# A change to a kernel

A Trainium2 kernel in Tile. Each change is traced through the code before it is run; then its result is given, and at the end why.

## The inputs

From the reference program:

~~~python
D_MODEL = 1024
BATCH = 1
SEQ = 256
DEPTH = 2
BLOCK_Q = 128
DIFF_HEADS = 4
DIFF_QK_DIM = 32
DIFF_V_DIM = 64
FOX_HEADS = 6
FOX_HEAD_DIM = 64
MLA_HEADS = 6
MLA_Q_RANK = 256
MLA_KV_RANK = 128
MLA_NOPE_DIM = 64
MLA_ROPE_DIM = 32
MLA_V_DIM = 64
ROPE_THETA = 10000.0
REL_BUCKETS = 32
REL_MAX_DIST = 128
DIFF_WIDTH = DIFF_HEADS * DIFF_V_DIM
FOX_WIDTH = FOX_HEADS * FOX_HEAD_DIM
MLA_WIDTH = MLA_HEADS * MLA_V_DIM
MIX_WIDTH = DIFF_WIDTH + FOX_WIDTH + MLA_WIDTH
IN_SIZES = (
    DIFF_HEADS * 2 * DIFF_QK_DIM,
    DIFF_HEADS * 2 * DIFF_QK_DIM,
    DIFF_WIDTH,
    FOX_WIDTH,
    FOX_WIDTH,
    FOX_WIDTH,
    FOX_HEADS,
    MLA_Q_RANK,
    MLA_KV_RANK,
    MLA_ROPE_DIM,
)
IN_WIDTH = sum(IN_SIZES)
IN_OFFSETS = tuple(int(o) for o in np.cumsum(IN_SIZES)[:-1])
D_FF_DENSE = 2816
N_EXPERTS = 8
TOP_K = 2
D_FF_EXPERT = 3584
N_DENSE = (DEPTH + 1) // 2
N_MOE = DEPTH // 2
NORM_EPS = 1e-6
kernel_name = "hymba_style_diff_fox_mla_moe_trunk"
~~~

The reference program's inputs, by name, type and shape:

~~~text
x: float32 [1, 256, 1024]
c: float32 [1, 1024]
w_ada: float32 [2, 1024, 6144]
b_ada: float32 [2, 6144]
attn_norm: float32 [2, 1024]
ffn_norm: float32 [2, 1024]
w_in: float32 [2, 1024, 2342]
b_forget: float32 [2, 6]
diff_lambda: float32 [2, 4, 32]
diff_subln: float32 [2, 64]
rel_bias: float32 [32, 4]
mla_q_norm: float32 [2, 256]
mla_kv_norm: float32 [2, 128]
w_uq: float32 [2, 256, 576]
w_ukv: float32 [2, 128, 768]
w_out: float32 [2, 1024, 1024]
ffn_w_gate: float32 [1, 1024, 2816]
ffn_w_up: float32 [1, 1024, 2816]
ffn_w_down: float32 [1, 2816, 1024]
router_w: float32 [1, 1024, 8]
moe_w_gate: float32 [1, 8, 1024, 3584]
moe_w_up: float32 [1, 8, 1024, 3584]
moe_w_down: float32 [1, 8, 3584, 1024]
final_norm: float32 [1024]
~~~

## The kernel

This version passes the check below. Parts that the changes do not touch are left out, as marked.

~~~python
import math
from contextlib import ExitStack, nullcontext
import concourse.bass as bass
import concourse.tile as tile
from concourse import mybir
from concourse._compat import with_exitstack
F32 = mybir.dt.float32
F32R = mybir.dt.float32r
BF = mybir.dt.bfloat16
I32 = mybir.dt.int32
AF = mybir.ActivationFunctionType
OP = mybir.AluOpType
AX = mybir.AxisListType
P = 128
D = 1024
KD = 8
S = 256
DEPTH = 2
EPS = 1e-6
FF = 2816
NE = 8
FE = 3584
NEG = -1e30
C_ID, C_ONE, C_GT, C_LT, C_IOTA, C_JLT, C_COS, C_SIN, C_MASK, C_N = 0, 128, 256, 384, 512, 640, 768, 832, 896, 1024
# ... lines 25 to 30 left out
):
    nc = tc.nc
    pe, act, dve, pool, sync = nc.tensor, nc.scalar, nc.vector, nc.gpsimd, nc.sync
    cpool = ctx.enter_context(tc.tile_pool(name="cpool", bufs=1))
    rawp = ctx.enter_context(tc.tile_pool(name="rawp", bufs=5))
    smp = ctx.enter_context(tc.tile_pool(name="smp", bufs=4))
    gfp = ctx.enter_context(tc.tile_pool(name="gfp", bufs=1))
    wkp = ctx.enter_context(tc.tile_pool(name="wkp", bufs=2))
    bigp = ctx.enter_context(tc.tile_pool(name="bigp", bufs=1))
    dramp = ctx.enter_context(tc.tile_pool(name="dramp", bufs=1, space=bass.MemoryType.DRAM))
    pmm = ctx.enter_context(tc.tile_pool(name="pmm", bufs=2, space=bass.MemoryType.PSUM))
    ptp = ctx.enter_context(tc.tile_pool(name="ptp", bufs=2, space=bass.MemoryType.PSUM))
    st2 = ExitStack()
    pdn = st2.enter_context(tc.tile_pool(name="pdn", bufs=4, space=bass.MemoryType.PSUM))
    st0 = ExitStack()
    whp = st0.enter_context(tc.tile_pool(name="whp", bufs=4, side="right"))
    wlp = st0.enter_context(tc.tile_pool(name="wlp", bufs=4, side="right"))
    modp = st0.enter_context(tc.tile_pool(name="modp", bufs=1, side="right"))
    mixp = st0.enter_context(tc.tile_pool(name="mixp", bufs=1, side="right"))
    st1 = ExitStack()
    accp = st1.enter_context(tc.tile_pool(name="accp", bufs=1, side="right"))
    def mm_bank():
        return pmm.tile([P, 512], F32, tag="mm", name="mm")
    def tp_bank():
        return ptp.tile([P, 512], F32, tag="tp", name="tp")
    def dn_bank():
        return pdn.tile([P, 512], F32, tag="dn", name="dn")
    cst = cpool.tile([P, C_N], F32, name="cst")
    c8 = cpool.tile([KD, P], F32, name="c8")
    sync.dma_start(c8, c.rearrange("b (k p) -> (b k) p", p=P))
    sync.dma_start(cst[:, 0:2 * P], cst_d[:, 0:2 * P])
    X = cpool.tile([P, 2, D], F32, name="X")
    ident = cst[:, C_ID:C_ID + P]
# ... lines 64 to 67 left out
    ahead = cst[:, C_JLT:C_JLT + 128].rearrange("p (t e j) -> p t e j", t=2, e=8)
    cos2 = cst[:, C_COS:C_COS + 64].rearrange("p (t r) -> p t r", t=2)
    sin2 = cst[:, C_SIN:C_SIN + 64].rearrange("p (t r) -> p t r", t=2)
    onesr = cpool.tile([P, P], F32R, name="onesr")
    act.copy(onesr, ones)
    rows_d = dramp.tile([6, D], F32, name="rows_d")
    mhalf = cpool.tile([P, 16], F32, name="mhalf")
    pool.memset(mhalf, -0.5)
    raw_state = {"pools": [rawp], "i": 0}
    def raw_tile():
        if hook.get("small"):
            return rawf.tile([P, 1024], F32, tag="rawf", name="rawf")
        ps = raw_state["pools"]
        t = ps[raw_state["i"] % len(ps)].tile([P, 2048], F32, tag="raw", name="raw")
        raw_state["i"] += 1
        return t
    pre = []
    def load_w(src, a, n, ahead=False):
        if pre and not ahead and not hook.get("small"):
            offset, v = pre.pop(0)
            assert offset == src.offset
            return v
        t = raw_tile()
        v = t[:, :a * n].rearrange("p (a n) -> p a n", a=a)
        sync.dma_start(v, src)
        return v
    hook = {"tick": None, "pool": 192}
    marks = {}
    queue = []
    def after(order, e):
        return tc.issue_after(marks[order[e]]) if e in order else nullcontext()
    def split(raw, a, n):
        hi = whp.tile([P, 1024], F32R, tag="hi", name="hi")
        lo = wlp.tile([P, 1024], F32R, tag="lo", name="lo")
# ... lines 102 to 113 left out
    def halves(raws):
        for k0, src, a, n in raws:
            step = max(1, 1024 // n)
            rv = None if hook.get("small") else load_w(src, a, n)
            for i in range(0, a, step):
                m = min(step, a - i)
                hv, lv = split(load_w(src[:, i:i + m], m, n) if rv is None else rv[:, i:i + m], m, n)
                yield [(k0 + i + j, hv[:, j], lv[:, j]) for j in range(m)]
                if hook["tick"] and i == 0:
                    hook["tick"]()
    def mm3(ps, xh, xl, wh, wl, start, stop):
        pe.matmul(ps, xh, wh, start=start, stop=False)
        pe.matmul(ps, xl, wh, start=False, stop=False)
        pe.matmul(ps, xh, wl, start=False, stop=stop)
    def rsqrt_mean(ss, n, inv):
        v = smp.tile([P, 16], F32, tag="rs_v", name="rs_v")[:, :n]
        y = smp.tile([P, 16], F32, tag="rs_y", name="rs_y")[:, :n]
        pool.tensor_scalar(v, ss, inv, EPS, op0=OP.mult, op1=OP.add)
        pool.tensor_tensor(y, v, mhalf[:, :n], op=OP.pow)
        return y
    def rsqrt_sum(ss):
        v = smp.tile([P, 1], F32, tag="rq_v", name="rq_v")
        y = smp.tile([P, 1], F32, tag="rq_y", name="rq_y")
        pool.tensor_scalar(v, ss[:, 0:1], ss[:, 1:2], 1.0 / D, op0=OP.add, op1=OP.mult)
        marks["pool"] = pool.tensor_tensor(y, v, mhalf[:, :1], op=OP.pow).ins
        return y
    NS = 582
    sm_t = modp.tile([P, DEPTH, NS], F32, name="sm_t")
    lam_t = cpool.tile([P, DEPTH, 4], F32, name="lam_t")
    small = []
    def small_prep():
        sync.dma_start(sm_t.rearrange("p l n -> p (l n)"), small_d.to_broadcast([P, DEPTH * NS]))
        for l in range(DEPTH):
            lam = lam_t[:, l, 2:3]
            gsub = sm_t[:, l, 384:448]
            small.append((sm_t[:, l, 0:256], sm_t[:, l, 256:384], gsub, sm_t[:, l, 448:454], lam))
# ... lines 150 to 166 left out
    c_act = cpool.tile([P, KD], F32, name="c_act")
    dve.tensor_copy(c_act, cps[:, :KD])
    NAMES = ["sh_a", "G_a", "g_a", "sh_f", "G_f", "g_f"]
    mod = {}
    def bc_load(src, n):
        r = raw_tile()[:, :n]
        sync.dma_start(r, src.to_broadcast([P, n]))
        return r
    def row_tile(nm):
        if nm == "g_f":
            return gfp.tile([P, D], F32, tag="g_f", name=nm)
        return modp.tile([P, D], F32, tag=nm if nm[0] == "g" else nm[0], name=nm)
    def gain_row(l, nm):
        return bc_load((attn_norm if nm == "G_a" else ffn_norm)[l:l + 1, :], D)
    def mod_row(l, i, banks, gain=None):
        nm = NAMES[i]
        t = row_tile(nm)
        if nm[0] == "G" and gain is None:
            gain = gain_row(l, nm)
        for h in range(2):
            cs = slice(512 * h, 512 * h + 512)
            if gain is not None:
                dve.scalar_tensor_tensor(t[:, cs], banks[h], 1.0, gain[:, cs], op0=OP.add, op1=OP.mult)
            else:
                act.copy(t[:, cs], banks[h])
        mod[l, nm] = t
    def sum_rows(acc, exact=False):
        banks = []
# ... lines 195 to 205 left out
    def spill_row(l, i, acc, banks):
        gain = None
        if NAMES[i][0] == "G":
            gain = raw_tile()[0:1, :D]
            sync.dma_start(gain, ffn_norm[l:l + 1, :])
        for h in range(2):
            cs = slice(512 * h, 512 * h + 512)
            if gain is not None:
                dve.scalar_tensor_tensor(acc[0:1, cs], banks[h][0:1, :], 1.0, gain[:, cs], op0=OP.add, op1=OP.mult)
            else:
                act.copy(acc[0:1, cs], banks[h][0:1, :])
        act.dma_start(rows_d[i:i + 1, :], acc[0:1, :])
    def fetch_row(l, i):
        t = row_tile(NAMES[i])
        sync.dma_start(t, rows_d[i:i + 1, :].to_broadcast([P, D]))
        mod[l, NAMES[i]] = t
    def ada_acc(l, i):
        acc = accp.tile([P, D], F32, tag="acc", name="acc", bufs=2)
        pool.memset(acc, 0.0)
        sync.dma_start(acc[0:1, :], b_ada[l:l + 1, D * i:D * i + D])
        wv = w_ada[l].rearrange("(k p) n -> p k n", p=P)
        for k in range(0, KD, 2):
            raw = load_w(wv[:, k:k + 2, D * i:D * i + D], 2, D)
            for j in range(2):
                ck = c_act[:, k + j:k + j + 1]
                dve.scalar_tensor_tensor(acc, raw[:, j], ck, acc, op0=OP.mult, op1=OP.add)
            yield acc
    def ada_seq(todo, spill=()):
        wait = []
        def close():
            l0, i0, a0 = wait.pop(0)
            if (l0, i0) in spill:
                spill_row(l0, i0, a0, sum_rows(a0))
            else:
                mod_row(l0, i0, sum_rows(a0, not spill))
        for l, i in todo:
            for n, acc in enumerate(ada_acc(l, i)):
                if n == 1 and wait:
                    close()
                yield
            wait.append((l, i, acc))
        yield
        close()
    def run_all(g):
        r = None
        for r in g:
            pass
        return r
    class Norm:
        def __init__(self, sh, G):
            self.sh, self.G, self.late = sh, G, None
            self.h = [wkp.tile([P, D], F32, tag="h", name="h") for _ in range(2)]
            self.ss = [smp.tile([P, 2], F32, tag="ss", name="ss") for _ in range(2)]
# ... lines 259 to 273 left out
        def prescale(self):
            for t in range(2):
                for h in range(2):
                    cs = slice(512 * h, 512 * h + 512)
                    act.activation(self.h[t][:, cs], X[:, t, cs], AF.Square, accum_out=self.ss[t][:, h:h + 1])
                pool.tensor_scalar(self.ss[t][:, 0:1], self.ss[t][:, 0:1], D * EPS, None, op0=OP.add)
                r = rsqrt_sum(self.ss[t])
                act.activation(self.h[t], X[:, t], AF.Copy, scale=r)
        def finish_half(self, q):
            if q == 0:
                self.T = (bigp.tile([P, KD, S], F32R, tag="xT_hi", name="xT_hi"), bigp.tile([P, KD, S], F32R, tag="xT_lo", name="xT_lo"))
            cs = slice(512 * q, 512 * q + 512)
            pool.tensor_mul(self.h[1][:, cs], self.h[1][:, cs], self.G[:, cs])
            dve.tensor_mul(self.h[0][:, cs], self.h[0][:, cs], self.G[:, cs])
            e = dve.tensor_add(self.h[0][:, cs], self.h[0][:, cs], self.sh[:, cs]).ins
            self.turn(0, q)
            with tc.issue_after(e):
                dve.tensor_add(self.h[1][:, cs], self.h[1][:, cs], self.sh[:, cs])
            self.turn(1, q)
        def turn(self, t, q):
            b = tp_bank().rearrange("p (k n) -> p k n", k=4)
            for k in range(4):
                pe.transpose(b[:, k], self.h[t][:, 512 * q + k * P:512 * q + (k + 1) * P], ident)
            hv, lv = (self.T[i][:, 4 * q:4 * q + 4, t * P:(t + 1) * P] for i in range(2))
            marks["act"] = act.copy(hv, b).ins
            marks["dve"] = dve.tensor_sub(lv, b, hv).ins
        def finish(self, t):
            if t == 0:
                self.T = (bigp.tile([P, KD, S], F32R, tag="xT_hi", name="xT_hi"), bigp.tile([P, KD, S], F32R, tag="xT_lo", name="xT_lo"))
            h = self.h[t]
            if t == 1 and self.late:
                self.late()
            r = rsqrt_sum(self.ss[t])
            for q in range(2):
                cs = slice(512 * q, 512 * q + 512)
                dve.scalar_tensor_tensor(h[:, cs], h[:, cs], r, self.sh[:, cs], op0=OP.mult, op1=OP.add)
                self.turn(t, q)
        def finish_both(self):
            self.T = (bigp.tile([P, KD, S], F32R, tag="xT_hi", name="xT_hi"), bigp.tile([P, KD, S], F32R, tag="xT_lo", name="xT_lo"))
# ... lines 313 to 332 left out
    def gemm_part(banks, hT, raws, n, done, blk=1):
# ... lines 334 to 346 left out
    def gemm_group(hT, raws, n, blk=1):
        banks = [mm_bank() for _ in range(2)]
        gemm_part(banks, hT, raws, n, 0, blk)
        return banks
    def in_cols(l, c0, n):
        win = w_in[l].rearrange("(k p) n -> p k n", p=P)
        return [(4 * i, win[:, 4 * i:4 * i + 4, c0:c0 + n], 4, n) for i in range(2)]
    COLS_E, COLS_A = (1920, 422), (0, 512)
    BM = accp.tile([P, 4, 384], F32, name="BM")
    W = 4 * 384
    scr = dramp.tile([P, W], F32, name="scr")
    def bm_build():
        t = accp.tile([P, D], F32, tag="acc", name="oh", bufs=2)
        oh, rbb = t[0:33, 0:384], t[0:33, 512:1024].rearrange("p (h n) -> p h n", h=4)
        pool.dma_start(oh, oh_d)
        rb = smp.tile([33, 4], F32, name="rb", bufs=1)
        pool.dma_start(rb, rb_d)
        pool.tensor_copy(rbb, rb[:, :, None].to_broadcast([33, 4, P]))
        for h in range(4):
            b = tp_bank()
            pe.matmul(b[:, :384], rbb[:, h], oh, start=True, stop=True)
            act.copy(BM[:, h], b[:, :384])
    def bm_store():
        with tc.issue_after(marks["act"]):
            act.dma_start(scr, BM.rearrange("p h i -> p (h i)"))
    def bm_load():
        src = bass.AP(tensor=scr.tensor, offset=scr.offset + 127, ap=[[W - 1, P], [384, 4], [1, S]])
        sync.dma_start(BM[:, :, 0:S], src)
        pool.tensor_copy(BM[:, :, S:384], BM[:, :, P:S])
    def startup(nrm):
        brow = mixp.tile([1, D], F32, tag="mT_lo", name="brow")
        act.dma_start(brow, b_ada[0:1, 0:D])
        cb = mixp.tile([P, KD, P], F32, tag="mT_hi", name="cb")
        dve.tensor_copy(cb, c_act[:, :, None].to_broadcast([P, KD, P]))
        acc = modp.tile([P, D], F32, tag="ga", name="acc0")
        dve.memset(acc, 0.0)
        act.dma_start(acc[0:1, :], b_ada[0:1, D:2 * D])
        gain = accp.tile([P, D], F32, tag="acc", name="gain", bufs=2)
# ... lines 385 to 421 left out
    def mixer(l, hT, after_fox, after_E=None, begun=None):
        lam_init = 0.8 - 0.6 * math.exp(-0.3 * l)
        mT = (mixp.tile([P, KD, S], F32R, tag="mT_hi", name="mT_hi"), mixp.tile([P, KD, S], F32R, tag="mT_lo", name="mT_lo"))
        with ExitStack() as st:
            ap = st.enter_context(tc.tile_pool(name=f"att{l}", bufs=1, side="right"))
            pp = st.enter_context(tc.tile_pool(name=f"prob{l}", bufs=2, side="right"))
            def wcols(c0, n):
                return in_cols(l, c0, n)
            identb = ap.tile([P, P], BF, name="identb")
            pool.tensor_copy(identb, ident)
            maskb = ap.tile([P, P], BF, name="maskb")
            pool.tensor_copy(maskb, cst[:, C_MASK:C_MASK + P])
            gq, gkv, gsub, bfg, lam = small[l]
            def pair_T(nat, hd, h0):
                o = ap.tile([P, 4, S], F32, tag="qkT", name="qkT", bufs=2)
                for t in range(2):
                    tb = tp_bank().rearrange("p (k n) -> p k n", k=4)
                    for k in range(4):
                        pe.transpose(tb[:hd, k], nat[:, t, 6 * (k // 2) + h0 + k % 2, :], ident)
                    (act.copy if t else dve.tensor_copy)(o[:hd, :, t * P:(t + 1) * P], tb[:hd])
                return o
            def probs(l1, l0, scale, p=None):
                mx = smp.tile([P, 4], F32, tag="mx", name="mx")
# ... lines 445 to 447 left out
                if p is None:
                    p = pp.tile([P, 2, 384], F32, tag="p", name="p")
                rs = smp.tile([P, 4], F32, tag="rs", name="rs")
# ... lines 451 to 453 left out
                ri = smp.tile([P, 4], F32, tag="ri", name="ri")
                dve.reciprocal(ri, rs)
                return p, ri
            def transpose_p(p, eng):
                tb = tp_bank().rearrange("p (k n) -> p k n", k=4)
                for i in range(3):
                    pe.transpose(tb[:, i], p[:, i * P:(i + 1) * P], ident)
                pt = pp.tile([P, 3, P], F32, tag="pt", name="pt", bufs=2)
                (act.copy if eng or l == 0 else dve.tensor_copy)(pt, tb[:, 0:3])
                return pt
# ... lines 464 to 478 left out
            def pair_V(p, v, h0, chunk):
                pts = [transpose_p(p[:, j], j) for j in range(2)]
                ob = dn_bank()
                for j in range(2):
                    o = ob[64 * j:64 * j + 64, 0:256]
                    pe.matmul(o[:, 0:128], v[:, 0, h0 + j], pts[j][:, 2], start=True, stop=True)
                    pe.matmul(o[:, 128:256], v[:, 0, h0 + j], pts[j][:, 0], start=True, stop=False)
                    pe.matmul(o[:, 128:256], v[:, 1, h0 + j], pts[j][:, 1], start=False, stop=True)
                act.copy(mT[0][:, chunk], ob[:, 0:256])
                marks["mla"] = dve.tensor_sub(mT[1][:, chunk], ob[:, 0:256], mT[0][:, chunk]).ins
            def pairs(nat, hd, v, chunk, scale, mid=None):
                ps = []
                for u in range(3):
                    ps.append(pair_S(pair_T(nat, hd, 2 * u), hd, scale))
                    if mid and u == 0:
                        mid()
                    if u:
                        pair_V(ps[u - 1], v(), 2 * (u - 1), chunk + u - 1)
                pair_V(ps[2], v(), 4, chunk + 2)
# ... lines 498 to 510 left out
            qk_m = ap.tile([P, 2 * 13 * 96], F32, tag="nat", name="qk_m").rearrange("p (t h d) -> p t h d", t=2, h=13)
            v_m = ap.tile([P, 2, 6, 64], F32, tag="v", name="v_m")
            cT = ap.tile([P, 1024], F32, tag="dqk", name="cT")[:, :3 * S].rearrange("p (k n) -> p k n", k=3)
            zf = ap.tile([P, 2, 6], F32, name="zf")
            for t in range(2):
                b = bE[t]
                cn = wkp.tile([P, D], F32, tag="h", name="cn")
                ss = smp.tile([P, 2], F32, tag="ss2", name="ss2")
# ... lines 519 to 529 left out
            for t in range(2):
# ... lines 531 to 540 left out
                rt = wkp.tile([P, D], F32, tag="h", name="rt")
# ... lines 542 to 550 left out
            az = ap.tile([P, 2, 6], F32, name="az")
            lf = ap.tile([P, 2, 6], F32, name="lf")
# ... lines 553 to 562 left out
            fG = ap.tile([P, 2, 6], F32, name="fG")
# ... lines 564 to 571 left out
            dqk = ap.tile([P, 1024], F32, tag="dqk", name="dqk").rearrange("p (t n) -> p t n", t=2)
            for t in range(2):
                (act.copy if t or l == 0 else dve.tensor_copy)(dqk[:, t], bA[t])
            dT = ap.tile([P, 4, S], F32, name="dT")
# ... lines 576 to 581 left out
            dv = ap.tile([P, 2, 4, 64], F32, name="dv")
            f_qk = ap.tile([P, 2 * 13 * 96], F32, tag="nat", name="f_qk")[:, :2 * 12 * 65].rearrange("p (t h d) -> p t h d", t=2, h=12)
# ... lines 584 to 589 left out
            def diff_S(h):
                lt = pp.tile([P, 2, 384], F32, tag="p", name="lt")
# ... lines 592 to 599 left out
                rl = smp.tile([P, 4], F32, tag="rl", name="rl")
# ... lines 601 to 607 left out
            def diff_V(p, h):
                pt = transpose_p(p[:, 0], h % 2)
                pe.matmul(dps[:, 0, h], pt[:, 2], dv[:, 0, h], start=True, stop=True)
                pe.matmul(dps[:, 1, h], pt[:, 0], dv[:, 0, h], start=True, stop=False)
                pe.matmul(dps[:, 1, h], pt[:, 1], dv[:, 1, h], start=False, stop=True)
# ... lines 613 to 623 left out
            od = ap.tile([P, 1024], F32, tag="dqk", name="od")[:, :512].rearrange("p (h d) -> p h d", h=8)
            osq = wkp.tile([P, D], F32, tag="h", name="osq")[:, :512].rearrange("p (h d) -> p h d", h=8)
            act.activation(osq, dps, AF.Square)
            dve.tensor_mul(od, dps, gsub[:, None, :].to_broadcast([P, 8, 64]))
            v8 = smp.tile([P, 8], F32, tag="v8", name="v8")
# ... lines 629 to 631 left out
            def diff_T():
                tb = tp_bank().rearrange("p (k n) -> p k n", k=2)
                for t in range(2):
                    for k in range(2):
                        pe.transpose(tb[:, k, t * P:(t + 1) * P], od[:, 4 * t + 2 * k:4 * t + 2 * k + 2, :].rearrange("p h d -> p (h d)"), ident)
                act.copy(mT[0][:, 0:2], tb)
                dve.tensor_sub(mT[1][:, 0:2], tb, mT[0][:, 0:2])
            fv = ap.tile([P, 2, 6, 64], F32, tag="v", name="fv")
            def get_fv():
                if "fv" not in mod:
                    mod["fv"] = 1
                    bD = gemm_group(hT, wcols(1536, 384), 384)
                    for t in range(2):
                        (act.copy if t else dve.tensor_copy)(fv[:, t], bD[t][:, 0:384].rearrange("p (h d) -> p h d", h=6))
                return fv
# ... lines 647 to 650 left out
    def out_proj(l, mT, nrm, between=None):
# ... lines 652 to 682 left out
        if l:
            nrm.finish_both()
    def in_srcs(w, c0, n):
        return [(4 * i, w[:, 4 * i:4 * i + 4, c0:c0 + n], 4, n) for i in range(2)]
    def gate_up(fp, xT, T, wg, wu, c0, n, blk=1, need=None):
        gs, ub = [], []
        for which, w in ((0, wg), (1, wu)):
# ... lines 690 to 704 left out
            for t in range(T):
                if which == 0:
                    a = fp.tile([P, 512], F32, tag=f"a{t}", name="a")
# ... lines 708 to 712 left out
    def down_srcs(wd, r0, n, step=2):
        raws = []
        for j in range(0, n // P, step):
            m = min(step, n // P - j)
            raws.append((j, wd[r0 + j * P:r0 + (j + m) * P, :].rearrange("(k p) n -> p k n", p=P), m, D))
        return raws
    def act_T(fp, gs, T, n):
        J = n // P
        hi = fp.tile([P, 4, T * P], F32R, tag="aT_hi", name="aT_hi")
        lo = fp.tile([P, 4, T * P], F32R, tag="aT_lo", name="aT_lo")
        for t in range(T):
            tb = tp_bank().rearrange("p (k n) -> p k n", k=4)
            for j in range(J):
                pe.transpose(tb[:, j], gs[t][:, j * P:(j + 1) * P], ident)
            act.copy(hi[:, :J, t * P:(t + 1) * P], tb[:, :J])
            dve.tensor_sub(lo[:, :J, t * P:(t + 1) * P], tb[:, :J], hi[:, :J, t * P:(t + 1) * P])
        return hi, lo
    def down(aT, T, raws, banks, J, start, stop):
        blk = 3 if stop and T > 1 else 2 if stop else 1
        hs = halves(raws)
# ... lines 733 to 743 left out
    def swiglu_stream(fp, jobs, on_done, between=None, blk0=1):
        pend = None
        banks = {}
        def finish(p):
            aT, T, raws, n, first, last, key = p
            if first:
                banks[key] = [[dn_bank() for _ in range(2)] for _ in range(T)]
            down(aT, T, raws, banks[key], n // P, first, last)
            if last:
                on_done(key, banks.pop(key))
# ... lines 754 to 764 left out
    def ticker(gen, per):
        acc = [0.0]
        def tick():
            acc[0] += per
            while acc[0] >= 1:
                acc[0] -= 1
                next(gen, None)
        hook["tick"] = tick
        return gen
# ... lines 774 to 783 left out
    with tc.tile_pool(name="ffn", bufs=2, side="right") as fp:
        wg = ffn_w_gate[0].rearrange("(k p) n -> p k n", p=P)
        wu = ffn_w_up[0].rearrange("(k p) n -> p k n", p=P)
        jobs = []
        c0 = 0
        ws = [512] * 4 + [384] * 2
        for i, n in enumerate(ws):
            jobs.append((None, hT, 2, wg, wu, ffn_w_down[0], c0, n, i == 0, i == len(ws) - 1, 0))
            c0 += n
        ada = ticker(ada_seq([(1, 4), (1, 5)] + [(1, 0), (1, 1), (0, 5), (1, 2)], [(1, 4), (1, 5)]), 0.72)
        box = []
        def ffn_done(key, banks):
            hook["tick"] = None
            n = Norm(mod[1, "sh_a"], mod[1, "G_a"])
            for t in range(2):
                for h in range(2):
                    n.part(t, h, banks[t][h], mod[0, "g_f"])
                n.finish(t)
            box.append(n)
        swiglu_stream(fp, jobs, ffn_done, None, blk0=2)
        hT = box[0].T
    before = ada
    ada = ada_seq([(1, 3)])
    def rows_1():
        run_all(ada)
        for i in (4, 5):
            fetch_row(1, i)
# ... lines 811 to 814 left out
    mp = ctx.enter_context(tc.tile_pool(name="moe", bufs=1))
    Hn = (mp.tile([P, 2, D], F32R, name="H_hi"), mp.tile([P, 2, D], F32R, name="H_lo"))
    rw = mp.tile([P, KD, NE], F32, name="rw")
    pool.dma_start(rw, router_w[0].rearrange("(k p) e -> p k e", p=P))
    trib = mp.tile([P, 2, P], BF, name="trib")
    dve.tensor_copy(trib[:, 0], tri_lt)
    dve.tensor_copy(trib[:, 1], ones)
    fold = mp.tile([2 * NE, NE], F32, name="fold")
    dve.tensor_add(fold, ident[:2 * NE, 0:NE], ident[:2 * NE, NE:2 * NE])
    rwr = mp.tile([P, KD, 2 * NE], F32R, name="rwr")
    raw2 = ctx.enter_context(tc.tile_pool(name="raw2", bufs=4, reuse_waits="tile"))
    def split_router():
        with tc.issue_after(marks["sq"]):
            act.copy(rwr[:, :, 0:NE], rw)
        with tc.issue_after(marks["gain"]):
            dve.tensor_sub(rwr[:, :, NE:2 * NE], rw, rwr[:, :, 0:NE])
    out_proj(1, mT, nrm, split_router)
    hT = nrm.T
    st0.close()
    raw3 = ctx.enter_context(tc.tile_pool(name="raw3", bufs=5, reuse_waits="tile"))
    raw_state.update(pools=[raw2] * 4 + [rawp] * 5 + [raw3] * 5, i=0)
    sel = mp.tile([P, 2, NE], BF, name="sel")
    comb = mp.tile([P, 2, NE], F32, name="comb")
    pos = mp.tile([P, 2, NE], F32, name="pos")
    lb = tp_bank()
    for k in range(KD):
        pe.matmul(lb[0:2 * NE, 0:S], rwr[:, k], hT[0][:, k], start=(k == 0), stop=False)
    for k in range(KD):
        pe.matmul(lb[0:NE, 0:S], rwr[:, k, 0:NE], hT[1][:, k], start=False, stop=(k == KD - 1))
    lT = mp.tile([2 * NE, S], F32, name="lT")
    marks["lT"] = act.copy(lT, lb[0:2 * NE, 0:S]).ins
    lb = tp_bank()
    for t in range(2):
        pe.matmul(lb[:, NE * t:NE * t + NE], lT[:, t * P:(t + 1) * P], fold, start=True, stop=True)
    lg = mp.tile([P, 2, NE], F32, name="lg")
    dve.tensor_copy(lg, lb[:, 0:2 * NE].rearrange("p (t e) -> p t e", t=2))
    gt = mp.tile([P, 2, NE, NE], F32, name="gt")
    dve.tensor_sub(gt, lg[:, :, None, :].to_broadcast([P, 2, NE, NE]), lg[:, :, :, None].to_broadcast([P, 2, NE, NE]))
    dve.tensor_tensor(gt, gt, ahead, op=OP.is_ge)
    rank = mp.tile([P, 2, NE], F32, name="rank")
    dve.reduce_sum(rank, gt, axis=AX.X)
    marks["sel"] = dve.tensor_scalar(sel, rank, 1.5, None, op0=OP.is_lt).ins
    pb = tp_bank()
    pe.matmul(pb[:, 0:8], trib[:, 0], sel[:, 0], start=True, stop=True)
    pe.matmul(pb[:, 8:16], trib[:, 1], sel[:, 0], start=True, stop=False)
    pe.matmul(pb[:, 8:16], trib[:, 0], sel[:, 1], start=False, stop=True)
    dve.scalar_tensor_tensor(pos, pb[:, 0:16].rearrange("p (t e) -> p t e", t=2), 1.0, sel, op0=OP.add, op1=OP.mult)
    cnt = mp.tile([P, 1], I32, name="cnt")
    def count():
        cb = tp_bank()
        pe.matmul(cb[:, 0:8], trib[:, 1], sel[:, 0], start=True, stop=False)
        pe.matmul(cb[:, 0:8], trib[:, 1], sel[:, 1], start=False, stop=True)
        cmax = mp.tile([P, 1], F32, name="cmax")
        dve.reduce_max(cmax, cb[:, 0:8], axis=AX.X)
        dve.tensor_copy(cnt, cmax)
    for t in range(2):
        with tc.issue_after(marks["sq"] if t == 0 else marks["act"]):
            marks["H"] = act.copy(Hn[0][:, t], nrm.h[t]).ins
        with tc.issue_after(marks["pool"]):
            pool.tensor_sub(Hn[1][:, t], nrm.h[t], Hn[0][:, t])
    def combine_weights():
        for t in range(2):
            m1 = smp.tile([P, 1], F32, tag="m1", name="m1")
            with tc.issue_after(marks["OHP"]):
                dve.reduce_max(m1, lg[:, t], axis=AX.X)
            pool.tensor_scalar(m1, m1, -1.0, None, op0=OP.mult)
            ex = smp.tile([P, NE], F32, tag="ex", name="ex")
            act.activation(ex, lg[:, t], AF.Exp, bias=m1)
            sm = smp.tile([P, 1], F32, tag="sm", name="sm")
            dve.scalar_tensor_tensor(comb[:, t], ex, 1.0, sel[:, t], op0=OP.mult, op1=OP.mult, accum_out=sm)
            dve.reciprocal(sm, sm)
            dve.tensor_scalar(comb[:, t], comb[:, t], sm, None, op0=OP.mult)
    st2.close()
    pup = ctx.enter_context(tc.tile_pool(name="pup", bufs=2, space=bass.MemoryType.PSUM))
    pyp = ctx.enter_context(tc.tile_pool(name="pyp", bufs=2, space=bass.MemoryType.PSUM))
    fpm = ctx.enter_context(tc.tile_pool(name="fpm", bufs=2))
    rawf = ctx.enter_context(tc.tile_pool(name="rawf", bufs=1))
    fin = rawf.tile([P, D], F32, name="fin")
    sync.dma_start(fin, final_norm.rearrange("(o d) -> o d", o=1).to_broadcast([P, D]))
    gf = mod[1, "g_f"]
    ss_f = mp.tile([P, 2, 2], F32, name="ss_f")
    T3, C = 3, 96
    WS = [1024, 1024, 1024, 512]
    def up_bank():
        return pup.tile([P, 512], F32, tag="up", name="up")
    def dn2_bank():
        return pyp.tile([P, 512], F32, tag="y", name="y")
    def pieces(src, r, n):
        step = (1024 if hook.get("small") else 2048) // n
        for i in range(0, r, step):
            m = min(step, r - i)
            yield i, m, load_w(src[:, i:i + m], m, n)
    def place(banks, t, w):
        return banks[t * w // 512], t * w % 512
    def project(x, n, src, w, banks):
        nw = w // 4
        for k0, m, raw in pieces(src, KD, w):
            for k in range(m):
                for t in range(T3):
                    b, o = place(banks, t, nw)
                    xs = x[:, k0 + k, C * n + 32 * t:C * n + 32 * t + 32]
                    for j in range(4):
                        pe.matmul(b[32 * j:32 * j + 32, o:o + nw], xs, raw[:, k, nw * j:nw * j + nw],
                                  start=(k0 + k == 0 and o == 0), stop=(k0 + k == KD - 1), skip_group_check=True)
    def back(aT, w, src, banks, first, last):
        nw = w // 4
        R = w // P
        for m0, mm_, raw in pieces(src, R, D):
            for i in range(mm_):
                m = m0 + i
                j, cc = m * P // nw, m * P % nw // P
                for t in range(T3):
                    b, o = place(banks, t, 256)
                    for q in range(4):
                        pe.matmul(b[32 * q:32 * q + 32, o:o + 256], aT[:, cc, t, 32 * j:32 * j + 32], raw[:, i, 256 * q:256 * q + 256],
                                  start=(first and m == 0 and o == 0), stop=(last and m == R - 1), skip_group_check=True)
    def groups(w):
        per = 512 // w
        return [(b, b * per, min(per, T3 - b * per)) for b in range((T3 + per - 1) // per)]
    def turn_units(a, w):
        nc_ = w // 4 // P
        aT = fpm.tile([P, 2, T3, P], F32, tag="aT", name="aT")
        flat = aT.rearrange("p c t n -> p (c t n)")
        idx = [(cc, t) for cc in range(nc_) for t in range(T3)]
        for b0 in range(0, len(idx), 4):
            part = idx[b0:b0 + 4]
            tb = tp_bank()
            for i, (cc, t) in enumerate(part):
                pe.transpose(tb[:, i * P:(i + 1) * P], a[:, t, cc * P:(cc + 1) * P], ident)
            (dve.tensor_copy if b0 else act.copy)(flat[:, b0 * P:(b0 + len(part)) * P], tb[:, :len(part) * P])
        return aT
    def moe_pass(base, fin=None):
        posb = pos
        if base:
            posb = smp.tile([P, 2, NE], F32, tag="posb", name="posb", bufs=1)
            dve.tensor_scalar(posb, pos, float(-base), None, op0=OP.add)
        hot = {}
        def one_hot(pr):
            if pr % 2 == 0:
                hot[pr // 2] = fpm.tile([P, 2, 4, C], F32R, tag="OHP", name="OHP", bufs=1)
            OHP = hot[pr // 2]
            for t in range(2):
                marks["OHP"] = dve.tensor_tensor(OHP[:, t, pr % 2 * 2:pr % 2 * 2 + 2], iota[:, None, 0:C].to_broadcast([P, 2, C]),
                                                 posb[:, t, 2 * pr:2 * pr + 2, None].to_broadcast([P, 2, C]), op=OP.is_equal).ins
        def gather(pr):
            xg = bigp.tile([P, KD, S], F32, tag=("xT_hi", "xT_lo")[pr % 2], name="xg")[:, :, 0:2 * C]
            for k in range(0, KD, 2):
                b = tp_bank()[:, 0:4 * C].rearrange("p (k n) -> p k n", k=2)
                for kk in range(2):
                    for i in range(2):
                        for t in range(2):
                            pe.matmul(b[:, kk], Hn[i][:, t, (k + kk) * P:(k + kk + 1) * P], hot[pr // 2][:, t, pr % 2 * 2:pr % 2 * 2 + 2],
                                      start=(i == 0 and t == 0), stop=(i == 1 and t == 1))
                (act.copy if k % 4 else dve.tensor_copy)(xg[:, k:k + 2], b)
            return xg
        def scatter(e, banks):
            final = fin is not None and e == NE - 1
            Y = wkp.tile([P, D], F32, tag="h", name="Y")
            for t in range(T3):
                b, o = place(banks, t, 256)
                for q in range(4):
                    cq = slice(256 * q, 256 * q + 256)
                    dve.tensor_mul(Y[32 * t:32 * t + 32, cq], b[32 * q:32 * q + 32, o:o + 256], gf[32 * q:32 * q + 32, cq])
            tb = tp_bank()
            for t in range(2):
                pe.transpose(tb[0:C, t * P:(t + 1) * P], hot[e // 4][:, t, e % 4].bitcast(F32), ident)
            pt = fpm.tile([P, S], F32R, tag="ptm", name="ptm", bufs=1)
            act.copy(pt[0:C], tb[0:C, 0:S])
            yh = fpm.tile([P, D], F32R, tag="yh", name="yh", bufs=1)
            yl = fpm.tile([P, D], F32R, tag="yl", name="yl", bufs=1)
            for h in range(2):
                cs = slice(512 * h, 512 * h + 512)
                act.copy(yh[0:C, cs], Y[0:C, cs])
                dve.tensor_sub(yl[0:C, cs], Y[0:C, cs], yh[0:C, cs])
            for t in range(2):
                for h in range(2):
                    cs = slice(512 * h, 512 * h + 512)
                    b = (up_bank if final and t else tp_bank)()
                    pe.matmul(b, pt[0:C, t * P:(t + 1) * P], yh[0:C, cs], start=True, stop=False)
                    pe.matmul(b, pt[0:C, t * P:(t + 1) * P], yl[0:C, cs], start=False, stop=True)
                    dve.scalar_tensor_tensor(X[:, t, cs], b, comb[:, t, e:e + 1], X[:, t, cs], op0=OP.mult, op1=OP.add)
                    if final:
                        act.activation(b, X[:, t, cs], AF.Square, accum_out=ss_f[:, t, h:h + 1])
                        if h == 0:
                            pool.tensor_scalar(ss_f[:, t, 0:1], ss_f[:, t, 0:1], D * EPS, None, op0=OP.add)
                if final:
                    r = rsqrt_sum(ss_f[:, t])
                    o = wkp.tile([P, D], F32, tag="h", name="o")
                    for q in range(2):
                        cq = slice(512 * q, 512 * q + 512)
                        dve.scalar_tensor_tensor(o[:, cq], X[:, t, cq], r, fin[:, cq], op0=OP.mult, op1=OP.mult)
                        sync.dma_start(out[0, t * P:(t + 1) * P, cq], o[:, cq])
        nxt = None
        pend = None
        ybanks = None
        def finish(p):
            nonlocal ybanks
            e, aT, w, src, first, last = p
            if first:
                ybanks = [dn2_bank() for _ in range(2)]
            back(aT, w, src, ybanks, first, last)
            if last:
                scatter(e, ybanks)
        for e in range(NE):
            if e % 4 == 0:
                one_hot(e // 2)
                xg = gather(e // 2)
            elif e % 2 == 0:
                xg = nxt
            wg = moe_w_gate[0, e].rearrange("(k p) n -> p k n", p=P)
            wu = moe_w_up[0, e].rearrange("(k p) n -> p k n", p=P)
            c0 = 0
            for s_, w in enumerate(WS):
                nw = w // 4
                gs = groups(nw)
                gb = [mm_bank() for _ in gs]
                project(xg, e % 2, wg[:, :, c0:c0 + w], w, gb)
                a = fpm.tile([P, T3, 256], F32, tag="a", name="a")
                for b, t0, n in gs:
                    act.activation(a[:, t0:t0 + n, 0:nw], gb[b][:, 0:n * nw].rearrange("p (t n) -> p t n", t=n), AF.Silu)
                ub = [up_bank() for _ in gs]
                project(xg, e % 2, wu[:, :, c0:c0 + w], w, ub)
                for b, t0, n in gs:
                    av = a[:, t0:t0 + n, 0:nw]
                    dve.tensor_mul(av, av, ub[b][:, 0:n * nw].rearrange("p (t n) -> p t n", t=n))
                src = moe_w_down[0, e, c0:c0 + w].rearrange("(m p) n -> p m n", p=P)
                if pend:
                    finish(pend)
                pend = (e, turn_units(a, w), w, src, s_ == 0, s_ == len(WS) - 1)
                if base == 0 and e == 0 and s_ == 0:
                    count()
                    combine_weights()
                if s_ == 1 and e % 4 == 0:
                    one_hot(e // 2 + 1)
                if s_ == 1 and e % 4 == 1:
                    nxt = gather(e // 2 + 1)
                c0 += w
            if e % 4 == 3:
                finish(pend)
                pend = None
                yield
    def load_ahead(e):
        c0 = 0
        for w in WS[:1]:
            for wt in (moe_w_gate, moe_w_up):
                src, r = wt[0, e].rearrange("(k p) n -> p k n", p=P)[:, :, c0:c0 + w], 2048 // w
                for i in range(0, KD, r):
                    v = src[:, i:i + r]
                    pre.append((v.offset, load_w(v, r, w, ahead=True)))
            c0 += w
    main = moe_pass(0, fin)
    next(main)
    load_ahead(4)
    rv = nc.values_load(cnt[0:1, 0:1], min_val=0, max_val=S)
    with tc.If(rv > C):
        hook["small"] = True
        for b in (C, 2 * C):
            for _ in moe_pass(b):
                pass
        hook["small"] = False
    for _ in main:
        pass
_INS = ["x", "c", "w_ada", "b_ada", "attn_norm", "ffn_norm", "w_in", "w_uq", "w_ukv", "w_out", "ffn_w_gate",
        "ffn_w_up", "ffn_w_down", "router_w", "moe_w_gate", "moe_w_up", "moe_w_down", "final_norm"]
_PACKED = ["b_forget", "diff_lambda", "diff_subln", "rel_bias", "mla_q_norm", "mla_kv_norm"]
_OUTS = [((1, S, D), "float32")]
def _constants():
# ... lines 1082 to 1091 left out
    cst[:, C_JLT:C_JLT + 128] = np.tile(np.where(e[None, :] < e[:, None], f(0), np.finfo(f).tiny).reshape(1, 64), (1, 2))
# ... lines 1093 to 1109 left out
def _layout(inputs):
    import numpy as np
    g = {n: np.asarray(inputs[n]) for n in _PACKED}
    rows = [np.concatenate([g["mla_q_norm"][l], g["mla_kv_norm"][l], g["diff_subln"][l], g["b_forget"][l],
                            g["diff_lambda"][l].reshape(-1)]) for l in range(DEPTH)]
    small = np.ascontiguousarray(np.concatenate(rows)[None, :])
    rb = np.concatenate([g["rel_bias"], np.ones((1, 4), np.float32)], 0)
    return small, rb
def kernel(**inputs):
# ... lines 1119 to 1129 left out
    for name, a in vals:
        arrays[f"in_{name}_dram"] = a
        args.append(nc.dram_tensor(f"in_{name}_dram", a.shape, _mybir.dt.from_np(a.dtype), kind="ExternalInput").ap())
    for i, (shape, dtype) in enumerate(_OUTS):
        dt = _mybir.dt.from_np(_np.dtype(dtype))
        args.append(nc.dram_tensor(f"out_{i}_dram", shape, dt, kind="ExternalOutput").ap())
# ... lines 1136 to 1140 left out
~~~

## The check

Each version is built for the chip and then run in the instruction-level simulator with its race detector on. The run must end, and the outputs must be finite and agree with the reference within bounds. A version can fail by a data race, a semaphore race, a deadlock, NaN or inf, wrong values, a read of memory that it has not written, or a refusal by the build. The simulator fills memory that was never written with NaN and refuses most reads of bytes that still belong to an earlier tile. Tile gives a tile its slot at its first write; tiles of one tag take their slots in the order in which the code first writes them, while other ready work may be reordered; a deadlock over slots is found when the kernel is built. The race detector takes semaphore waits and drains, with what follows from them, as order. Queue order serves between TensorE's matmuls and transposes, except in the row-tile case below; on another engine it does not order a compute instruction's write after an earlier compute instruction's read, whatever the distance. It also counts as data races, when nothing orders them, two engines on one PSUM bank and 32-partition quadrant, reads included; two matmuls from different row tiles of one tiling mode into one bank and quadrant; and two Pool instructions in which different Q7 cores both read or both write the same 16 partitions, the cores being counted from each operand's start partition. A wait on an engine's compute instruction covers its earlier compute instructions. Most reads of SBUF or PSUM bytes last written under another tensor's name are refused, padding included.

## Change 1, to the kernel above

~~~diff
--- before.py
+++ after.py
@@ -833,6 +833,10 @@
     st0.close()
     raw3 = ctx.enter_context(tc.tile_pool(name="raw3", bufs=5, reuse_waits="tile"))
     raw_state.update(pools=[raw2] * 4 + [rawp] * 5 + [raw3] * 5, i=0)
+    for wt, c0, n in ((moe_w_gate, 0, 4), (moe_w_up, 0, 4), (moe_w_gate, 1024, 4), (moe_w_up, 1024, 2)):
+        for k in range(0, 2 * n, 2):
+            v = wt[0, 0].rearrange("(k p) n -> p k n", p=P)[:, k:k + 2, c0:c0 + 1024]
+            pre.append((v.offset, load_w(v, 2, 1024, ahead=True)))
     sel = mp.tile([P, 2, NE], BF, name="sel")
     comb = mp.tile([P, 2, NE], F32, name="comb")
     pos = mp.tile([P, 2, NE], F32, name="pos")
@@ -867,6 +871,7 @@
         cmax = mp.tile([P, 1], F32, name="cmax")
         dve.reduce_max(cmax, cb[:, 0:8], axis=AX.X)
         dve.tensor_copy(cnt, cmax)
+    count()
     for t in range(2):
         with tc.issue_after(marks["sq"] if t == 0 else marks["act"]):
             marks["H"] = act.copy(Hn[0][:, t], nrm.h[t]).ins
@@ -875,8 +880,7 @@
     def combine_weights():
         for t in range(2):
             m1 = smp.tile([P, 1], F32, tag="m1", name="m1")
-            with tc.issue_after(marks["OHP"]):
-                dve.reduce_max(m1, lg[:, t], axis=AX.X)
+            dve.reduce_max(m1, lg[:, t], axis=AX.X)
             pool.tensor_scalar(m1, m1, -1.0, None, op0=OP.mult)
             ex = smp.tile([P, NE], F32, tag="ex", name="ex")
             act.activation(ex, lg[:, t], AF.Exp, bias=m1)
@@ -933,7 +937,7 @@
         return [(b, b * per, min(per, T3 - b * per)) for b in range((T3 + per - 1) // per)]
     def turn_units(a, w):
         nc_ = w // 4 // P
-        aT = fpm.tile([P, 2, T3, P], F32, tag="aT", name="aT")
+        aT = fpm.tile([P, 2, T3, P], F32, tag="aT", name="aT", bufs=1)
         flat = aT.rearrange("p c t n -> p (c t n)")
         idx = [(cc, t) for cc in range(nc_) for t in range(T3)]
         for b0 in range(0, len(idx), 4):
@@ -943,7 +947,7 @@
                 pe.transpose(tb[:, i * P:(i + 1) * P], a[:, t, cc * P:(cc + 1) * P], ident)
             (dve.tensor_copy if b0 else act.copy)(flat[:, b0 * P:(b0 + len(part)) * P], tb[:, :len(part) * P])
         return aT
-    def moe_pass(base, fin=None):
+    def moe_pass(base, fin=None, first=None):
         posb = pos
         if base:
             posb = smp.tile([P, 2, NE], F32, tag="posb", name="posb", bufs=1)
@@ -951,13 +955,13 @@
         hot = {}
         def one_hot(pr):
             if pr % 2 == 0:
-                hot[pr // 2] = fpm.tile([P, 2, 4, C], F32R, tag="OHP", name="OHP", bufs=1)
+                hot[pr // 2] = fpm.tile([P, 2, 4, C], F32R, tag="OHB" if base else "OHP", name="OHP", bufs=1 if base else 2)
             OHP = hot[pr // 2]
             for t in range(2):
                 marks["OHP"] = dve.tensor_tensor(OHP[:, t, pr % 2 * 2:pr % 2 * 2 + 2], iota[:, None, 0:C].to_broadcast([P, 2, C]),
                                                  posb[:, t, 2 * pr:2 * pr + 2, None].to_broadcast([P, 2, C]), op=OP.is_equal).ins
         def gather(pr):
-            xg = bigp.tile([P, KD, S], F32, tag=("xT_hi", "xT_lo")[pr % 2], name="xg")[:, :, 0:2 * C]
+            xg = bigp.tile([P, KD, S], F32, tag=("xT_hi", "xT_lo")[1 if base else pr % 2], name="xg")[:, :, 0:2 * C]
             for k in range(0, KD, 2):
                 b = tp_bank()[:, 0:4 * C].rearrange("p (k n) -> p k n", k=2)
                 for kk in range(2):
@@ -967,25 +971,33 @@
                                       start=(i == 0 and t == 0), stop=(i == 1 and t == 1))
                 (act.copy if k % 4 else dve.tensor_copy)(xg[:, k:k + 2], b)
             return xg
-        def scatter(e, banks):
-            final = fin is not None and e == NE - 1
+        def take(banks):
             Y = wkp.tile([P, D], F32, tag="h", name="Y")
             for t in range(T3):
                 b, o = place(banks, t, 256)
-                for q in range(4):
+                for q in range(2):
                     cq = slice(256 * q, 256 * q + 256)
                     dve.tensor_mul(Y[32 * t:32 * t + 32, cq], b[32 * q:32 * q + 32, o:o + 256], gf[32 * q:32 * q + 32, cq])
-            tb = tp_bank()
-            for t in range(2):
-                pe.transpose(tb[0:C, t * P:(t + 1) * P], hot[e // 4][:, t, e % 4].bitcast(F32), ident)
-            pt = fpm.tile([P, S], F32R, tag="ptm", name="ptm", bufs=1)
-            act.copy(pt[0:C], tb[0:C, 0:S])
+                for q in range(2, 4):
+                    cq = slice(256 * q, 256 * q + 256)
+                    act.copy(Y[32 * t:32 * t + 32, cq], b[32 * q:32 * q + 32, o:o + 256])
+            dve.tensor_mul(Y[0:C, 512:1024], Y[0:C, 512:1024], gf[0:C, 512:1024])
             yh = fpm.tile([P, D], F32R, tag="yh", name="yh", bufs=1)
             yl = fpm.tile([P, D], F32R, tag="yl", name="yl", bufs=1)
             for h in range(2):
                 cs = slice(512 * h, 512 * h + 512)
                 act.copy(yh[0:C, cs], Y[0:C, cs])
                 dve.tensor_sub(yl[0:C, cs], Y[0:C, cs], yh[0:C, cs])
+            return yh, yl
+        def turn_hot(e):
+            tb = tp_bank()
+            for t in range(2):
+                pe.transpose(tb[0:C, t * P:(t + 1) * P], hot[e // 4][:, t, e % 4].bitcast(F32), ident)
+            pt = fpm.tile([P, S], F32R, tag="ptm", name="ptm", bufs=1)
+            act.copy(pt[0:C], tb[0:C, 0:S])
+            return pt
+        def scatter(e, pt, yh, yl):
+            final = fin is not None and e == NE - 1
             for t in range(2):
                 for h in range(2):
                     cs = slice(512 * h, 512 * h + 512)
@@ -1007,6 +1019,7 @@
         nxt = None
         pend = None
         ybanks = None
+        late = []
         def finish(p):
             nonlocal ybanks
             e, aT, w, src, first, last = p
@@ -1014,11 +1027,13 @@
                 ybanks = [dn2_bank() for _ in range(2)]
             back(aT, w, src, ybanks, first, last)
             if last:
-                scatter(e, ybanks)
+                late.append((e, turn_hot(e), *take(ybanks)))
         for e in range(NE):
-            if e % 4 == 0:
-                one_hot(e // 2)
-                xg = gather(e // 2)
+            if e == 0:
+                one_hot(0)
+                xg = gather(0)
+                if base == 0:
+                    yield
             elif e % 2 == 0:
                 xg = nxt
             wg = moe_w_gate[0, e].rearrange("(k p) n -> p k n", p=P)
@@ -1029,9 +1044,11 @@
                 gs = groups(nw)
                 gb = [mm_bank() for _ in gs]
                 project(xg, e % 2, wg[:, :, c0:c0 + w], w, gb)
-                a = fpm.tile([P, T3, 256], F32, tag="a", name="a")
+                a = fpm.tile([P, T3, 256], F32, tag="a", name="a", bufs=1)
                 for b, t0, n in gs:
                     act.activation(a[:, t0:t0 + n, 0:nw], gb[b][:, 0:n * nw].rearrange("p (t n) -> p t n", t=n), AF.Silu)
+                if late:
+                    scatter(*late.pop())
                 ub = [up_bank() for _ in gs]
                 project(xg, e % 2, wu[:, :, c0:c0 + w], w, ub)
                 for b, t0, n in gs:
@@ -1042,32 +1059,22 @@
                     finish(pend)
                 pend = (e, turn_units(a, w), w, src, s_ == 0, s_ == len(WS) - 1)
                 if base == 0 and e == 0 and s_ == 0:
-                    count()
                     combine_weights()
                 if s_ == 1 and e % 4 == 0:
                     one_hot(e // 2 + 1)
-                if s_ == 1 and e % 4 == 1:
+                if s_ == 2 and e % 4 == 3 and e < NE - 1:
+                    one_hot(e // 2 + 1)
+                if s_ == 2 and e % 2 and e < NE - 1:
                     nxt = gather(e // 2 + 1)
                 c0 += w
-            if e % 4 == 3:
-                finish(pend)
-                pend = None
-                yield
-    def load_ahead(e):
-        c0 = 0
-        for w in WS[:1]:
-            for wt in (moe_w_gate, moe_w_up):
-                src, r = wt[0, e].rearrange("(k p) n -> p k n", p=P)[:, :, c0:c0 + w], 2048 // w
-                for i in range(0, KD, r):
-                    v = src[:, i:i + r]
-                    pre.append((v.offset, load_w(v, r, w, ahead=True)))
-            c0 += w
+        finish(pend)
+        scatter(*late.pop())
     main = moe_pass(0, fin)
     next(main)
-    load_ahead(4)
     rv = nc.values_load(cnt[0:1, 0:1], min_val=0, max_val=S)
     with tc.If(rv > C):
         hook["small"] = True
+        combine_weights()
         for b in (C, 2 * C):
             for _ in moe_pass(b):
                 pass
~~~

### Trace

**Step 1. The diff in order.**
- After `raw_state.update(...)`: weight loads for expert 0 are issued early into raw2, rawp and raw3, and `pre` is filled.
- `count()` moves ahead of the Hn copies. It touches one tp bank, `cmax` and `cnt`.
- `combine_weights` loses `issue_after(marks["OHP"])`.
- `aT` goes to bufs=1.
- `moe_pass` gains an unused argument `first=None`.
- `one_hot`: tag `OHP` with bufs=2 when base is 0, otherwise tag `OHB` with bufs=1.
- `gather`: base passes always use tag `xT_lo`.
- `scatter` is split into `take`, `turn_hot` and `scatter`. Half of the Y reads move to ACT, and `gf` is applied to columns 512:1024 afterwards from partitions 0:C.
- `late` delays the scatter to the next stage.
- Flow: only e == 0 gathers directly, and the main pass yields right after it. `one_hot(2)` and all later gathers run at s_ == 2 of an odd expert. The flush after e%4 == 3 becomes one flush at the end.
- `a` goes to bufs=1.
- `load_ahead` is gone, and `combine_weights()` is also called inside the If.

**Step 2. Prefetch.** Does the count fit the slots and the order of use? The loop makes 4+4+4+2 = 14 loads of 2*1024 floats. The pools are 4+5+5 = 14 slots, one each. Use: stage 0 gate takes 4 pieces (step 2048//1024 = 2) and up takes 4. Stage 1 gate takes 4, and up takes 2 from `pre` and then 2 fresh. The first down load is `finish(pend)` in stage 1, after `pre` is empty. Slices are the same `[:, k:k+2, c0:c0+1024]`, so `assert offset == src.offset` holds. Inside the If, `not hook.get("small")` keeps `pre` untouched.

**Step 3. count().** `trib`, `sel` and `ones` are written before it, and `cnt` is written before `values_load`. The two matmuls share one group, start then stop. Closed.

**Step 4. combine_weights.** `lg` and `sel` are written earlier. The removed wrapper only ordered DVE work. The If call writes `comb` before `scatter` reads it in the base passes. The second call rewrites the same values, and Tile orders those writes after the earlier reads.

**Step 5. Space in fpm.** OHP is 2*4*96*4 = 3072 bytes. It was one slot and is now two plus one OHB, so +6144. `aT` is 2*3*128*4 = 3072 bytes and loses one slot. `a` is 3*256*4 = 3072 bytes and loses one. The net is 0.

**Step 6. take.** For t=0 and t=1 the bank is 0 (offsets 0 and 256), and for t=2 it is bank 1. DVE reads quadrants 0 and 1, ACT reads 2 and 3. The Trainium skill's PSUM page states that different quadrants of a bank may be accessed at the same time, and Tile orders the pair anyway. ACT may read PSUM and write SBUF. The later multiply has Y and `gf`, both from partition 0. `gf` is a row broadcast to all partitions by `fetch_row`, so `gf[0:C]` holds the same values. Rows 0:96 of Y are all written (3*32) before they are read.

**Step 7. xg in a base pass.** Every gather shares the one `xT_lo` slot. `gather(1)` is written at e=1, s_=2, while stage 3 of e=1 still reads the old xg. Is that a cycle? The first two gather banks can be filled, and their copies wait for the old xg. Stage 3's gate and up matmuls write mm and up banks, not tp. The `a` slot for stage 3 needs the transposes of stage 2, and `turn_units(a, w)` stands before the gather in the code. The rawf loads for stage 3 also stand before `finish`'s down loads. Those matmuls can therefore run ahead, the old xg is released, and the copies follow. No cycle here.

In the main pass, pr=0 is in `xT_hi` and remains live across the If, while the base passes use `xT_lo`. That does not collide.

**Step 8. one_hot in the main pass.** hot[0] takes slot 0. At e=3, s_=2, `one_hot(2)` makes hot[1] in slot 1 (bufs=2). hot[0] is last read by `turn_hot(3)` in e=4, s_=0. Two slots hold both tiles.

**Step 9. one_hot in a base pass (bufs=1).** Take b = 96.
- e=0: `one_hot(0)` writes hot[0] in the only OHB slot. s_=1 adds `one_hot(1)`, same tile.
- e=1, s_=2: `gather(1)` reads hot[0].
- e=3, s_=0: `finish` of expert 2's last stage calls `turn_hot(2)`, reading hot[0].
- e=3, s_=2: `one_hot(2)` has pr%2 == 0, so it makes hot[1] with tag OHB. Then `nxt = gather(2)` reads hot[1] (`hot[pr // 2]` with pr = 2).
- e=4, s_=0: `finish(pend)` with pend = (3, ..., last=True) runs `turn_hot(3)`, which transposes `hot[e // 4]`, with 3//4 = 0: hot[0].

So hot[0] is read after hot[1] is first written in code order. Can reordering pull that read forward, as in step 7?

**Step 10. Following the waits.** The first write of hot[1] waits for the release of hot[0], and the release depends on all its accessors, including the transposes of `turn_hot(3)`. Those write `tb = tp_bank()`. Tiles of tag tp are first written in code order, and the four banks of `gather(2)` stand earlier in that order. The first write of each of those banks is a matmul with operand `hot[pr // 2]`, which is hot[1].

The chain is: hot[1]'s DVE write → release of hot[0] → `turn_hot(3)` transpose → its tp tile after `gather(2)`'s tp tiles → `gather(2)` matmul → hot[1]'s DVE write. It closes. Spare tp banks do not help, since the order of first writes is fixed. In step 7 the blocking readers used mm and up banks; here the blocking reader itself needs tp.

**Step 11. Is this path built?** The If body is traced for b = 96 and 192 whatever `cnt` is at run time, so its tiles are scheduled at build. The old code flushed at e%4 == 3 and called `one_hot` only afterwards, so hot[0] was finished first. That flush is gone.

**Step 12. Remaining places.** `late` is popped before the next `take`, so yh, yl and pt (bufs=1) are consumed first. The last `finish(pend)` and `scatter` close expert 7. Lines left out belong to earlier phases and do not enter this chain.

**Step 13. Weighing.** Prefetch, space, PSUM reads and the main pass hold. The one fault is the single OHB slot with two overlapping lives, closed into a cycle by the tp order. It exists on every schedule and would be met when the kernel is built. The forecast is a deadlock over slots.

Verdict before the run: it deadlocks (chance of passing: 5 in 100).

### Result

The version deadlocked.

~~~text
DeadlockException: Deadlock detected!
Tile posb_16046 (needed by I-16047, InstTensorScalarPtr from kernel.py::954) is waiting for a slot of tag 'posb' (without tag= or offset=, a tile's tag is its name) of pool 'smp' (bufs=1); all of that tag's slots are held by posb_4782.
Tile OHP_9987 (needed by I-9988, InstTensorTensor from kernel.py::961) is waiting for a slot of tag 'OHB' of pool 'fpm' (bufs=1); all of that tag's slots are held by OHP_4784.
Tile rawf_10378 (needed by I-10379, InstDMACopy from kernel.py::92) is waiting for a slot of tag 'rawf' (without tag= or offset=, a tile's tag is its name) of pool 'rawf' (bufs=1); all of that tag's slots are held by rawf_10364.
If the tiles on a line above must be live at the same time, raise bufs= for their tag or give some of them another tag.
  line 1143, in kernel: with _tile.TileContext(nc) as tc:
~~~

## Trying a fix

Steps 9 and 10 found it: `OHP_9987` is hot[1], refused the `OHB` slot by `OHP_4784`, hot[0]; `posb_16046` and `rawf_10378` wait downstream. A repair must finish `turn_hot(3)` before `one_hot(2)`; a second `OHB` slot would cost 3072 bytes per partition.

~~~diff
--- before.py
+++ after.py
@@ -1021,4 +1021,5 @@
         ybanks = None
         late = []
+        turned = {}
         def finish(p):
             nonlocal ybanks
@@ -1028,5 +1029,5 @@
             back(aT, w, src, ybanks, first, last)
             if last:
-                late.append((e, turn_hot(e), *take(ybanks)))
+                late.append((e, turned.pop(e), *take(ybanks)))
         for e in range(NE):
             if e == 0:
@@ -1063,4 +1064,6 @@
                 if s_ == 1 and e % 4 == 0:
                     one_hot(e // 2 + 1)
+                if s_ == 2:
+                    turned[e] = turn_hot(e)
                 if s_ == 2 and e % 4 == 3 and e < NE - 1:
                     one_hot(e // 2 + 1)
~~~

Every read of hot[0] now stands before hot[1] is first written, so one `OHB` slot suffices and no space is added. The single `ptm` slot is held longer, but expert e-1 is scattered at stage 1 of expert e, before `turn_hot(e)` at stage 2. The remaining risk is a fault hidden behind this one, in the If body or the main pass after it. A pass is likely. Chance of passing: 84 in 100.

The patched version passed the check.

The run confirms the cure, though the patched version was not run on a chip: hot[0]'s readers end before hot[1] is written. "must finish" is too strong, since two `OHB` slots would also break the cycle; whether they fit was not tried. The main pass needed no move, and its second `OHP` slot is now likely spare. What is given up is a longer hold of `ptm`; the change's prefetch and early gathers stay.

## Why change 1 failed

A tile's slot is freed only after its last access, here a read, and, as the check's text states, tiles of one tag take their slots in the order in which the code first writes them. With one slot for both tiles, a last reader that must take its own bank behind a user of the replacement can therefore never run. Before the change, the flush at `e % 4 == 3` ran `scatter` first, so one slot was enough.

On a chip. The build stops while the instructions are being ordered, so no program exists and nothing reaches a chip.

The trace in hindsight. Steps 9 and 10 decided it. The message prints the held slot but no tp line, so that link rests on the order rule in the check's text. Step 11 is borne out, since the blocked tiles belong to passes inside the If. The patched version keeps the prefetch, the slot counts, the split PSUM reads and the early gathers on the shared `xT_lo`, so the doubts of steps 2, 5, 6 and 7 are settled for this check. The trace did not foresee the `rawf` and `posb` waits, which follow from the same stall.

To carry over. When a change puts a new tile's first write ahead of an old tile's last use in the code, count the live tiles per tag for every branch of `bufs=`. Where they exceed the slots, check whether that last use waits, through data or through the order of first writes in another tag, on an instruction that needs the new tile.
